# A change to a kernel

A Trainium2 kernel in Tile. Each change is traced through the code before it is run; then its result is given, and at the end why.

## The reference

~~~python
import math
import jax, jax.numpy as jnp
from jax import lax
import numpy as np
D_MODEL = 1024
BATCH = 1
SEQ = 512
DEPTH = 2
HEAD_DIM = 64
A_GROUPS = ((128, 1), (512, 4), (2048, 16))
A_HEADS_PER_GROUP = 4
A_HEADS = A_HEADS_PER_GROUP * len(A_GROUPS)
A_WIDTH = A_HEADS * HEAD_DIM
B_HEADS = D_MODEL // HEAD_DIM
B_WIDTH = B_HEADS * HEAD_DIM
N_A = DEPTH // 2
N_B = DEPTH - N_A
D_FF = 2816
CONV_W = 3
ROPE_DIM = HEAD_DIM // 4
ROPE_THETA = 500000.0
BLK = 128
EPS = 1e-6
NEG = -1e30
kernel_name = "yoco_dilated_fox_convffn_trunk"
def rms_norm(x, g):
    x32 = x.astype(jnp.float32)
    y = x32 * lax.rsqrt(jnp.mean(x32 * x32, axis=-1, keepdims=True) + EPS)
    return (y * g.astype(jnp.float32)).astype(x.dtype)
def rope_tables(T):
    pos = jnp.arange(T, dtype=jnp.float32)
    inv = ROPE_THETA ** (-jnp.arange(0, ROPE_DIM, 2, dtype=jnp.float32) / ROPE_DIM)
    ang = pos[:, None] * inv[None, :]
    return jnp.cos(ang), jnp.sin(ang)
def apply_rope(t, cos, sin):
    half = ROPE_DIM // 2
    c = cos[None, :, None, :].astype(t.dtype)
    s = sin[None, :, None, :].astype(t.dtype)
    x1 = t[..., :half]
    x2 = t[..., half:ROPE_DIM]
    return jnp.concatenate([x1 * c - x2 * s, x2 * c + x1 * s, t[..., ROPE_DIM:]], axis=-1)
def banded_attention(q, k, v, n_back):
    N, L, H, D = q.shape
    nb = L // BLK
    qb = q.reshape(N, nb, BLK, H, D)
    kb = k.reshape(N, nb, BLK, H, D)
    vb = v.reshape(N, nb, BLK, H, D)
    def with_prev(t):
        prev = jnp.pad(t[:, :-1], ((0, 0), (1, 0), (0, 0), (0, 0), (0, 0)))
        return jnp.concatenate([prev, t], axis=2)
    kc, vc = with_prev(kb), with_prev(vb)
    s = jnp.einsum('nbqhd,nbkhd->nbhqk', qb, kc).astype(jnp.float32) * (D ** -0.5)
    rel = (jnp.arange(BLK)[:, None] + BLK) - jnp.arange(2 * BLK)[None, :]
    band = (rel >= 0) & (rel <= n_back)
    has_prev = (jnp.arange(nb)[:, None, None] > 0) | (jnp.arange(2 * BLK)[None, None, :] >= BLK)
    mask = band[None] & has_prev
    s = jnp.where(mask[None, :, None], s, NEG)
    m = jnp.max(s, axis=-1, keepdims=True)
    p = jnp.exp(s - m)
    l = jnp.sum(p, axis=-1, keepdims=True)
    o = jnp.einsum('nbhqk,nbkhd->nbqhd', (p / l).astype(v.dtype), vc)
    lse = (m + jnp.log(l))[..., 0]
    return o.reshape(N, L, H, D), lse.transpose(0, 1, 3, 2).reshape(N, L, H)
def dilated_mixer(xn, w_qkv, w_o, cos, sin):
    B, T, _ = xn.shape
    qkv = xn @ w_qkv
    q, k, v = jnp.split(qkv, 3, axis=-1)
    q = apply_rope(q.reshape(B, T, A_HEADS, HEAD_DIM), cos, sin)
    k = apply_rope(k.reshape(B, T, A_HEADS, HEAD_DIM), cos, sin)
    v = v.reshape(B, T, A_HEADS, HEAD_DIM)
    G = A_HEADS_PER_GROUP
    outs, lses = [], []
    for g, (window, r) in enumerate(A_GROUPS):
        L = T // r
        Lp = -(-L // BLK) * BLK
        def gather(t):
            t = t[:, :, g * G:(g + 1) * G].reshape(B, L, r, G, HEAD_DIM)
            t = t.transpose(0, 2, 1, 3, 4).reshape(B * r, L, G, HEAD_DIM)
            return jnp.pad(t, ((0, 0), (0, Lp - L), (0, 0), (0, 0)))
        o, lse = banded_attention(gather(q), gather(k), gather(v), window // r)
        o = o[:, :L].reshape(B, r, L, G, HEAD_DIM).transpose(0, 2, 1, 3, 4).reshape(B, T, G, HEAD_DIM)
        lse = lse[:, :L].reshape(B, r, L, G).transpose(0, 2, 1, 3).reshape(B, T, G)
        outs.append(o)
        lses.append(lse)
    alpha = jax.nn.softmax(jnp.stack(lses, axis=0), axis=0)
    o = jnp.concatenate([outs[g] * alpha[g][..., None].astype(outs[g].dtype)
                         for g in range(len(A_GROUPS))], axis=2)
    return o.reshape(B, T, A_WIDTH) @ w_o
def fox_mixer(xn, w_q, w_o, k, v, c):
    B, T, _ = xn.shape
    q = (xn @ w_q).reshape(B, T, B_HEADS, HEAD_DIM)
    c_t = c.transpose(0, 2, 1)
    scale = HEAD_DIM ** -0.5
    outs = []
    for i in range(T // BLK):
        q0, q1 = i * BLK, (i + 1) * BLK
        s = jnp.einsum('bqhd,bkhd->bhqk', q[:, q0:q1], k[:, :q1]).astype(jnp.float32) * scale
        s = s + (c_t[:, :, q0:q1, None] - c_t[:, :, None, :q1])
        causal = jnp.arange(q0, q1)[:, None] >= jnp.arange(q1)[None, :]
        s = jnp.where(causal, s, NEG)
        p = jax.nn.softmax(s, axis=-1).astype(v.dtype)
        outs.append(jnp.einsum('bhqk,bkhd->bqhd', p, v[:, :q1]))
    o = jnp.concatenate(outs, axis=1)
    return o.reshape(B, T, B_WIDTH) @ w_o
def conv_ffn(xn, w_up, cw, cb, w_down):
    a = xn @ w_up
    T = a.shape[1]
    ap = jnp.pad(a, ((0, 0), (CONV_W - 1, 0), (0, 0)))
    a = sum(ap[:, j:j + T] * cw[j] for j in range(CONV_W)) + cb
    gate, val = jnp.split(a, 2, axis=-1)
    return (jax.nn.gelu(gate, approximate=True) * val) @ w_down
def setup_inputs(seed: int = 0) -> dict:
    key = jax.random.key(seed)
    ks = jax.random.split(key, 14)
    def nrm(k, shape, fan_in):
        return jax.random.normal(k, shape, jnp.float32) * fan_in ** -0.5
    return {
        "x": jax.random.normal(ks[0], (BATCH, SEQ, D_MODEL), jnp.float32),
        "norm_gains": 1.0 + 0.05 * jax.random.normal(ks[1], (DEPTH, 4, D_MODEL), jnp.float32),
        "w_qkv_a": nrm(ks[2], (N_A, D_MODEL, 3 * A_WIDTH), D_MODEL),
        "w_o_a": nrm(ks[3], (N_A, A_WIDTH, D_MODEL), A_WIDTH),
        "w_q_b": nrm(ks[4], (N_B, D_MODEL, B_WIDTH), D_MODEL),
        "w_o_b": nrm(ks[5], (N_B, B_WIDTH, D_MODEL), B_WIDTH),
        "kv_norm": 1.0 + 0.05 * jax.random.normal(ks[6], (D_MODEL,), jnp.float32),
        "w_kvf": nrm(ks[7], (D_MODEL, 2 * B_WIDTH + B_HEADS), D_MODEL),
        "b_f": 3.0 + 0.5 * jax.random.normal(ks[8], (B_HEADS,), jnp.float32),
        "w_up": nrm(ks[9], (DEPTH, D_MODEL, 2 * D_FF), D_MODEL),
        "conv_w": nrm(ks[10], (DEPTH, CONV_W, 2 * D_FF), CONV_W),
        "conv_b": 0.01 * jax.random.normal(ks[11], (DEPTH, 2 * D_FF), jnp.float32),
        "w_down": nrm(ks[12], (DEPTH, D_FF, D_MODEL), D_FF),
    }
def reference(x, norm_gains, w_qkv_a, w_o_a, w_q_b, w_o_b, kv_norm, w_kvf, b_f,
              w_up, conv_w, conv_b, w_down):
    B, T, _ = x.shape
    cos, sin = rope_tables(T)
    h = x
    k_sh = v_sh = c_sh = None
    for l in range(DEPTH):
        g = norm_gains[l]
        if l < N_A:
            mix = dilated_mixer(rms_norm(h, g[0]), w_qkv_a[l], w_o_a[l], cos, sin)
        else:
            if l == N_A:
                kvf = rms_norm(h, kv_norm) @ w_kvf
                k_sh = kvf[..., :B_WIDTH].reshape(B, T, B_HEADS, HEAD_DIM)
                v_sh = kvf[..., B_WIDTH:2 * B_WIDTH].reshape(B, T, B_HEADS, HEAD_DIM)
                log_f = jax.nn.log_sigmoid((kvf[..., 2 * B_WIDTH:] + b_f).astype(jnp.float32))
                c_sh = jnp.cumsum(log_f, axis=1)
            j = l - N_A
            mix = fox_mixer(rms_norm(h, g[0]), w_q_b[j], w_o_b[j], k_sh, v_sh, c_sh)
        h = h + rms_norm(mix, g[1])
        f = conv_ffn(rms_norm(h, g[2]), w_up[l], conv_w[l], conv_b[l], w_down[l])
        h = h + rms_norm(f, g[3])
    return h
_drawn_inputs = setup_inputs
def setup_inputs(seed=0):
    import zlib
    import numpy as np
    out = dict(_drawn_inputs(seed))
    spreads = {}
    factors = {'conv_b': 4.734}
    for name, (base, spread) in spreads.items():
        noise = np.random.default_rng([zlib.crc32(name.encode()), seed]).standard_normal(out[name].shape)
        drawn = base * np.exp(spread * noise) if base else spread * noise
        out[name] = __import__('jax').numpy.asarray(drawn.astype(out[name].dtype))
    for name, factor in factors.items():
        out[name] = (out[name] * factor).astype(out[name].dtype)
    return out
~~~

## The kernel

This version passes the check below. Parts that the changes do not touch are left out, as marked.

~~~python
from contextlib import ExitStack
from itertools import chain
import concourse.bass as bass
import concourse.tile as tile
from concourse import mybir
from concourse.masks import make_identity
from concourse._compat import with_exitstack
F32 = mybir.dt.float32
F32R = mybir.dt.float32r
BF16 = mybir.dt.bfloat16
AF = mybir.ActivationFunctionType
ALU = mybir.AluOpType
# ... lines 13 to 17 left out
DFF = 2816
NF = DFF // 128
# ... lines 20 to 22 left out
SEVEN = 4, 5, 7, 8, 10, 11, 13, 14, 16, 17, 19
ADDED = (6, 9, 12, 15, 18), (18,)
ND = NF // 2
LAST = 3
class Weights:
    def __init__(self, nc, new_raw, new_pair, pieces):
        self.nc, self.new_raw, self.new_pair, self.pieces = nc, new_raw, new_pair, pieces
        self.ahead, self.ahead_dma = 4, 2
# ... lines 31 to 67 left out
    def high_added(self):
        self.high(True)
        self.low_added()
    def split(self, n):
        while self.n_split < min(n, len(self.pieces)):
            self.high()
            self.low()
    def get(self):
        self.n_get += 1
        self.split(self.n_get + self.ahead - 1)
        return self.ready.pop(self.n_get - 1)
@with_exitstack
def trunk_kernel(ctx, tc, x, norm_gains, w_qkv_a, w_o_a, w_q_b, w_o_b, kv_norm, w_kvf, b_f,
                 w_up, conv_w, conv_b, w_down, rope, out):
    nc = tc.nc
    act, dve, pool, pe, sp = nc.scalar, nc.vector, nc.gpsimd, nc.tensor, nc.sync
# ... lines 84 to 124 left out
    dT = [tc.dram_tile([ND, 128, 2048], F32, name=f"dT{l}") for l in range(2)]
    def add_ffn(l):
        for c in range(NF):
            add_cols(w_up[l], c * 128)
            add_cols(w_up[l], DFF + c * 128)
        for j in range(ND):
# ... lines 131 to 133 left out
        add_rows(w_down[l], range(1, NF, 2))
# ... lines 135 to 156 left out
    W = Weights(nc, new_raw, lambda: t8([128, 2, 1024], F32R, name="w"), pieces)
    ctx.enter_context(tc.manual_schedule())
    h = cst.tile([128, NB, D], F32, name="h")
    def load_x(b):
        sp.dma_start(h[:, b, :], xv[b * 128:(b + 1) * 128, :])
    def load_gain(src, name):
        t = t4([128, D], name=name)
        sp.dma_start(t, bass.AP(tensor=src.tensor, offset=src.offset, ap=[[0, 128], [1, D]]))
# ... lines 165 to 168 left out
    sp.dma_start(g_row, norm_gains[0:1, 0, :])
# ... lines 170 to 183 left out
    sp.dma_start(rp, rope)
# ... lines 185 to 200 left out
    pool.affine_select(mask0[:, 0:128], mask0[:, 0:128], pattern=[[1, 128]], compare_op=ALU.is_ge,
                       fill=NEG, base=0, channel_multiplier=-1)
    pool.affine_select(mask0[:, 128:256], mask0[:, 128:256], pattern=[[-1, 128]], compare_op=ALU.is_ge,
                       fill=NEG, base=0, channel_multiplier=1)
# ... lines 205 to 239 left out
    class Mix:
# ... lines 241 to 244 left out
        def part(self, b, n, o, s, last):
# ... lines 246 to 252 left out
            elif n == 0:
# ... lines 254 to 259 left out
            r = small(1, "rs")
            dve.reciprocal(r, sd)
            for s in parts:
                dve.scalar_tensor_tensor(h[:, b, s], m[:, s], r, h[:, b, s], ALU.mult, ALU.add)
                if done is not None:
                    done(s)
    def new_xT(name):
        hi = [t8([128, 4, T], F32R, name=f"{name}h{i}") for i in range(2)]
        lo = [t8([128, 4, T], F32R, name=f"{name}l{i}") for i in range(2)]
        return hi, lo
    def transpose_in(b, xn, xT, between=None):
        pts = []
        for i in range(2):
            pt = bank([128, 4, 128], name="xt_ps")
            for k in range(4):
                pe.transpose(pt[:, k, :], xn[:, (4 * i + k) * 128:(4 * i + k + 1) * 128], ident)
            pts.append(pt)
        s = slice(b * 128, b * 128 + 128)
        for i, pt in enumerate(pts):
            if i and between is not None:
                between()
            hi, lo = xT[0][i], xT[1][i]
            act.copy(hi[:, :, s], pt)
            dve.tensor_tensor(lo[:, :, s], pt, hi[:, :, s].bitcast(F32), ALU.subtract)
    def xs(xT, kc, s):
        return xT[0][kc // 4][:, kc % 4, s], xT[1][kc // 4][:, kc % 4, s]
    def feat_mm(w, xT, o, s):
        wh, wl = (t.rearrange("p (k c) -> p k c", k=8) for t in w)
        for kc in range(KD):
            bh, bl = xs(xT, kc, s)
            mm3(o[:, s], wh[:, kc, :], wl[:, kc, :], bh, bl, kc == 0, kc == KD - 1)
    ALL, LO, HI = slice(0, 512), slice(0, 256), slice(256, 512)
    class Proj:
        def __init__(self, KC, R, get_act):
            self.KC, self.R, self.get_act = KC, R, get_act
            self.w, self.banks, self.done = {}, {}, set()
        def weight(self, kc):
            while len(self.w) <= kc:
                self.w[len(self.w)] = W.get()
            return self.w[kc]
        def step(self, kc, b, hf):
            ah, al = self.get_act(kc)
            w = self.weight(kc)
            s = slice(b * 128, b * 128 + 128)
            if kc == 0:
                self.banks[b, hf] = bank([128, 512], name="acc")
            mm3(self.banks[b, hf], ah[:, s], al[:, s], w[0][:, H2[hf]], w[1][:, H2[hf]], kc == 0, kc == self.KC - 1)
        def both(self, kc, b):
            if (kc, b) not in self.done:
# ... lines 309 to 321 stand in the diff
                    if b == 2:
                        hook()
                    for kc in range(n):
                        self.both(kc, b)
            for b in range(NB):
                for hf in range(2):
                    for i in range(self.R):
                        if b == 0 and hf == 0:
                            W.ahead = ahead + self.R - i
                        self.step(n + i, b, hf)
                    bd.half(b, hf, hf, self.banks[b, hf])
            W.ahead = 4
    class Boundary:
        order = (0, 1, 2, 3)
        narrow = False
        def __init__(self, gain_mix, gain_next, name):
            self.mix, self.gain_next, self.name = Mix(gain_mix), gain_next, name
            self.xn, self.r = {}, {}
            self.xT = None
        def half(self, i, n, hf, o):
            b = self.order[i]
            self.mix.half(b, n, hf, o)
            if n == 0:
                if i >= 2:
                    self.transpose(self.order[i - 2])
                if i >= 1:
                    self.norm(self.order[i - 1])
            else:
                self.mix.add(b)
        def norm(self, b):
            self.r[b] = rstd_h(b)
            self.xn[b] = normed(b, self.r[b], by_half(self.gain_next))
        def transpose(self, b):
            if self.xT is None:
                self.xT = new_xT(self.name)
            transpose_in(b, self.xn.pop(b), self.xT)
    class SharedBoundary(Boundary):
        order = (2, 3, 0, 1)
        def __init__(self, gain_mix, gains, name):
            super().__init__(gain_mix, None, name)
            self.gains = gains
        def half(self, i, n, hf, o):
            b = self.order[i]
            self.mix.half(b, n, hf, o)
            if (i, n) == (3, 0):
                self.transpose(self.order[1], lambda: self.norm(self.order[2]))
            elif n == 0 and i >= 1:
                self.norm(self.order[i - 1])
            if n == 1:
# ... lines 371 to 404 left out
    class Final:
# ... lines 406 to 409 left out
        def out(self, b):
            self.mix.add(b, H2, lambda s: sp.dma_start(outv[b * 128:(b + 1) * 128, s], h[:, b, s]))
# ... lines 412 to 419 left out
    def first_products(bd, n):
        bd.norm(3)
        outs = [bank([128, T], name="first") for _ in range(n)]
        ws = []
        for i, o in enumerate(outs):
            ws.append(W.get())
            feat_mm(ws[i], bd.xT, o, LO)
            if i == 0:
                bd.transpose(2)
            if i == 2:
                bd.transpose(3)
        for w, o in zip(ws, outs):
            feat_mm(w, bd.xT, o, HI)
        return outs
    def load_conv(l):
        rows = t2([44, 4, 128], name="cv_rows")
        for j in range(3):
            sp.dma_start(rows[:, j, :], conv_w[l, j].rearrange("(c p) -> c p", p=128))
        sp.dma_start(rows[:, 3, :], conv_b[l].rearrange("(c p) -> c p", p=128))
# ... lines 439 to 446 left out
    def down_sums(pairs, place, queue, lag, behind):
        live, n = [], len(pairs)
        for i in range(n + lag + behind):
            if i < n:
                l, j = pairs[i]
                a, b = place()
                live.append((a, b))
                r = w_down[l][j * 256:j * 256 + 256, :].rearrange("(c p) d -> c p d", p=128)
                sp.dma_start(a, r[0])
                sp.dma_start(b[:, 0:512], r[1, :, 512:1024])
                sp.dma_start(b[:, 512:1024], r[1, :, 0:512])
            if 0 <= i - lag < n:
                a, b = live[i - lag]
                dve.tensor_tensor(a[:, 0:512], a[:, 512:1024], a[:, 0:512], ALU.subtract)
                dve.tensor_tensor(a[:, 512:1024], b[:, 0:512], a[:, 512:1024], ALU.subtract)
                dve.tensor_tensor(b[:, 0:512], b[:, 0:512], a[:, 0:512], ALU.subtract)
                dve.tensor_tensor(b[:, 512:1024], b[:, 512:1024], b[:, 0:512], ALU.subtract)
            i -= lag + behind
            if i >= 0:
                l, j = pairs[i]
                for q, t in enumerate(live[i]):
                    queue.dma_start(dT[l][j, :, q * 1024:q * 1024 + 1024], t)
            yield
    def in_one():
# ... lines 471 to 474 left out
    def ffn(l, bd, cp, nxt, ahead):
        hD = tc.dram_tile([NF, 128, T], F32, name="hD")
        sD = tc.dram_tile([ND, 128, 256], F32, name="sD")
        hc = {}
        def taps(c, banks, between=None):
            bb = t4([128, 2, T], name="bb")
            for s, ch in ((0, c), (1, NF + c)):
# ... lines 482 to 511 left out
            dve.tensor_tensor(v[0][:, :, LO], v[0][:, :, HI], v[0][:, :, LO], ALU.subtract)
            dve.tensor_tensor(v[0][:, :, HI], v[1][:, :, HI], v[0][:, :, HI], ALU.subtract)
            yield
            dve.tensor_tensor(v[1][:, :, HI], v[1][:, :, HI], v[0][:, :, LO], ALU.subtract)
            dve.tensor_tensor(v[1][:, :, LO], v[1][:, :, LO], v[1][:, :, HI], ALU.subtract)
            yield
            for X, src in ((XA, v[0]), (XB, v[1])):
                X += [t8([128, 4, T], F32R, name="xsh"), t8([128, 4, T], F32R, name="xsl")]
                for k in (0, 2):
                    act.copy(X[0][:, k:k + 2], src[:, k:k + 2])
                    dve.tensor_tensor(X[1][:, k:k + 2], src[:, k:k + 2], X[0][:, k:k + 2].bitcast(F32), ALU.subtract)
                    yield
        halves, rest, late = {}, {}, []
        def split_pair(pair, src, n=1024):
            act.copy(pair[:, 0, :n], src)
            yield
            dve.tensor_tensor(pair[:, 1, :n], src, pair[:, 0, :n].bitcast(F32), ALU.subtract)
        def add_low(w, raw):
            act.activation(w[:, 1], raw, AF.Copy, scale=-1.0)
            pool.dma_start(w[:, 1], raw, accum_op=ALU.add)
        def sub_low(w, raw, n=1024):
            dve.tensor_tensor(w[:, 1, :n], raw, w[:, 0, :n].bitcast(F32), ALU.subtract)
        def weights_a(c):
            if c >= NF:
                return
            if c not in SEVEN:
                for i in range(2):
                    if c in ADDED[i]:
                        W.high_added()
                    else:
                        W.high()
                        W.low()
                    yield
                return
            r0, r1 = W.take(2)
            w = [t8([128, 2, 1024], F32R, name="w") for _ in range(2)]
            sa, sb = (t4([128, 1024], name="wsum") for _ in range(2))
            a11, a12, a21, a22 = r0[:, 0:512], r0[:, 512:1024], r1[:, 0:512], r1[:, 512:1024]
            act.copy(w[0][:, 0], r0)
            if c - 1 not in SEVEN:
                add_low(w[0], r0)
            dve.tensor_tensor(sa[:, 0:512], a11, a21, ALU.subtract)
            dve.tensor_tensor(sb[:, 0:512], a21, a22, ALU.add)
            yield
            dve.tensor_tensor(sa[:, 512:1024], sb[:, 0:512], a11, ALU.subtract)
            if c - 1 not in SEVEN:
                act.copy(w[1][:, 0], sa)
                add_low(w[1], sa)
            v = [t.rearrange("p s (q k c) -> p s q k c", q=2, k=4) for t in w]
# ... lines 561 to 567 stand in the diff
                act.copy(w1[:, 0], sa)
                sub_low(w0, r0)
            w = [t8([128, 2, 1024], F32R, name="w") for _ in range(2)]
            dve.tensor_tensor(sb[:, 512:1024], a12, sa[:, 512:1024], ALU.subtract)
            act.copy(w[1][:, 0, 0:512], a22)
            if c - 1 in SEVEN:
                sub_low(w1, sa)
            yield
# ... lines 576 to 583 stand in the diff
            v = [t.rearrange("p s (q k c) -> p s q k c", q=2, k=4) for t in w]
            halves[c].update(S1=v[0][:, :, 0], S4=v[0][:, :, 1], A22=v[1][:, :, 0])
            yield
        acts, one, two, raws, later2 = {}, {}, {}, {}, {}
        H = slice(0, 512), slice(512, 1024)
        a11, s1_, s3_, s2_ = (slice(i * 256, i * 256 + 256) for i in range(4))
        def pair_load(j):
            if j < ND:
                acts[j] = k = t8([128, 1024], name="dact")
                sp.dma_start(k[:, 0:512], hD[2 * j])
                sp.dma_start(k[:, s2_], hD[2 * j + 1, :, 256:512])
        def pair_sums(j):
            pair_load(j + 1)
            k = acts[j]
            dve.tensor_tensor(k[:, s3_], k[:, a11], k[:, s1_], ALU.subtract)
            dve.tensor_tensor(k[:, s1_], k[:, s1_], k[:, s2_], ALU.add)
            dve.tensor_tensor(k[:, s2_], k[:, s1_], k[:, a11], ALU.subtract)
            pool.dma_start(sD[j], k[:, s2_])
        def pair_highs(j):
            raws[j] = [*W.take(2), acts.pop(j)]
            one[j] = [t8([128, 2, 1024], F32R, name="w") for _ in range(3)]
            for w, r in zip(one[j], raws[j]):
                act.copy(w[:, 0], r)
        def pair_lows(j):
            for w, r in zip(one[j], raws.pop(j)):
                dve.tensor_tensor(w[:, 1], r, w[:, 0].bitcast(F32), ALU.subtract)
        def load_two(j):
            if j < ND:
                later2[j] = k, r4 = t4([128, 768], name="dact2"), t2([128, 512], name="dt4")
                sp.dma_start(k[:, 0:256], sD[j])
                sp.dma_start(k[:, 256:768], hD[2 * j + 1])
                sp.dma_start(r4, dT[l][j, :, 1536:2048])
        def pair_two(j):
            if j >= ND:
                return
            r1, = W.take(1)
            load_two(j + 1)
            k, r4 = later2.pop(j)
            w, ac = t8([128, 2, 1024], F32R, name="w"), t8([128, 2048], F32R, name="w")
            t4l = t2([128, 512], F32R, name="dt4l")
            act.copy(w[:, 0], r1)
            dve.tensor_tensor(k[:, 0:256], k[:, 256:512], k[:, 0:256], ALU.subtract)
            act.copy(ac[:, 1536:2048], r4)
            act.copy(ac[:, 0:768], k)
            dve.tensor_tensor(w[:, 1], r1, w[:, 0].bitcast(F32), ALU.subtract)
            dve.tensor_tensor(t4l, r4, ac[:, 1536:2048].bitcast(F32), ALU.subtract)
            dve.tensor_tensor(ac[:, 768:1536], k, ac[:, 0:768].bitcast(F32), ALU.subtract)
            av = ac[:, 0:1536].rearrange("p (s c) -> p s c", s=2)
            two[j] = (av[:, 0], av[:, 1]), (w[:, 0], w[:, 1]), (ac[:, 1536:2048], t4l)
# ... lines 633 to 661 left out
        def run(steps):
            for _ in steps:
                pass
        def down(nxt, ahead):
# ... lines 666 to 669 left out
            for j in range(1, ND - 2):
# ... lines 671 to 673 left out
                if j + 3 < ND:
# ... lines 675 to 677 left out
                elif j + 3 == ND:
# ... lines 679 to 682 left out
            for bp in range(2):
                for j in (ND - 2, ND - 1):
# ... lines 685 to 693 left out
            last = range(ND - LAST, ND)
            for j in range(2, ND - 2):
                for bp in range(2):
                    p_21(j, bp)
                if 2 <= j - 2 < ND - LAST - 2:
                    p_1(j - 2, 0)
                    p_1(j - 2, 1)
                    two.pop(j - 2)
                pair_two(j + 3)
            W.n_get += 3 * ND
            for i, b in enumerate(nxt.order):
                if ahead and i < 3:
                    W.split(W.n_split + 1)
                if b >= 2:
                    nxt.half(i, 0, 1, db[b, 1])
                    for j in range(ND - 2, ND):
                        p_21(j, b - 2)
                    nxt.half(i, 1, 0, db[b, 0])
                    for bp in range(2):
                        p_1(last[0] - 2 + i, bp)
                    if ahead and i == 1:
                        W.split(W.n_split + 1)
                    continue
                narrow = nxt.narrow and i == NB - 1
                for j in last:
                    p_11(j, b, slice(0, 256) if narrow else slice(0, 512))
                if narrow:
                    nxt.part(b, 0, db[b, 0][:, 0:256], 0)
                else:
                    nxt.half(i, 0, 0, db[b, 0])
                for j in last:
                    p_12(j, b)
                if not narrow:
                    nxt.half(i, 1, 1, db[b, 1])
                    continue
                nxt.part(b, 1, db[b, 1], 512)
                for j in last:
                    p_11(j, b, slice(256, 512))
                nxt.part(b, 2, db[b, 0][:, 256:512], 256)
        def half_mm(o, w, x, s, start):
            for k in range(4):
                mm3(o, w[:, 0, k, :], w[:, 1, k, :], x[0][:, k, s], x[1][:, k, s], start and k == 0, k == 3, True)
        def up(w, o, kcs):
            wh, wl = (t.rearrange("p (k c) -> p k c", k=8) for t in w)
            for kc in kcs:
                bh, bl = xs(xT, kc, ALL)
                mm3(o, wh[:, kc, :], wl[:, kc, :], bh, bl, kc == 0, kc == KD - 1)
        base = W.n_get
        first = first_products(bd, 4)
        xT = bd.xT
# ... lines 744 to 762 stand in the diff
                x11, x21, x22 = [(xT[0][i], xT[1][i], s) for i, s in ((0, LO), (1, LO), (1, HI))]
                if begun:
                    banks, s1, s17 = begun
                else:
                    banks = [bank([128, T], name="up") for _ in range(2)]
                    s1, s17 = (t2([128, 256], name="csum") for _ in range(2))
                s12 = t2([128, 256], name="csum")
                o1, o2, o3, o4 = banks[0][:, LO], banks[0][:, HI], banks[1][:, LO], banks[1][:, HI]
                def prod(o, a, x, start=False, w=w):
                    half_mm(o, w[a], x[0:2], x[2], start)
                def begin():
                    act.copy(s1, o1)
                    prod(o3, "S3", (*XA, HI), True)
                    dve.tensor_tensor(s17, o3, s1, ALU.add)
                    prod(o2, "S2", (*XB, HI))
                def join():
                    dve.tensor_tensor(s12, o2, s1, ALU.add)
                if begun:
                    prod(o2, "S2", (*XB, HI))
                    product()
                    join()
                    bb = taps(*before)
                else:
                    prod(o1, "A11", x11, True)
                    product()
                    bb = taps(*before, begin)
                    join()
                prod(o3, "A22", (*XB, LO))
                prod(o1, "A12", x21)
                prod(o2, "S1", (*XA, LO))
                next(steps, None)
                glu(before[0], bb)
                next(steps, None)
                if c + 1 in SEVEN:
                    next(steps, None)
                dve.tensor_tensor(o4, o2, s17, ALU.add)
                if c + 1 in SEVEN:
                    begun = ([bank([128, T], name="up") for _ in range(2)],
                             *(t2([128, 256], name="csum") for _ in range(2)))
                    b1, b3 = (o[:, LO] for o in begun[0])
                    prod(b1, "A11", x11, True, halves[c + 1])
                    act.copy(begun[1], b1)
                    prod(b3, "S3", (*XA, HI), True, halves[c + 1])
                else:
                    begun = W.get(), bank([128, T], name="up")
                    up(*begun, range(4))
                prod(o2, "S4", x22)
                if c + 1 not in SEVEN:
                    next(steps, None)
                dve.tensor_tensor(o3, o3, s12, ALU.add)
                if c + 1 in SEVEN:
                    late.pop()()
                    dve.tensor_tensor(begun[2], b3, begun[1], ALU.add)
                else:
                    next(steps, None)
                dve.tensor_tensor(o2, o2, s1, ALU.add)
            else:
                banks = [bank([128, T], name="up") for _ in range(1 if begun else 2)]
                if begun:
                    w, first = begun
                    banks = [first, *banks]
                for s in range(2):
                    if s == 0 and begun:
                        up(*begun, range(4, KD))
# ... lines 827 to 834 stand in the diff
                        next(steps, None)
                        glu(before[0], bb)
                        if c >= NF - 2:
                            pair_highs(c - NF + 2)
                            pair_sums(c - NF + 3)
                    next(steps, None)
                    for _ in range(3):
                        next(extra, None)
            if c + 1 not in SEVEN or c + 2 in SEVEN:
                run(steps)
            before = c, banks
            if c == NF - 3:
                pair_sums(0)
        post(*before, lambda: pair_lows(1))
        pair_highs(2)
        pair_sums(3)
        pair_lows(2)
        product()
        pool.dma_start(hD[NF - 1], hc.pop(NF - 1))
        down(nxt, ahead)
        W.ahead = 4
    st0 = sml.tile([128, 4, 8], F32, tag="st0", name="st0", bufs=1)
    st = sml.tile([128, 3, 4, 8], F32, tag="st", name="st", bufs=1)
    xT = new_xT("xa")
    xP = new_xT("xp")
    xn = {}
    def by_fourth(a, spec="p k (l r) -> p k r l"):
        return a.rearrange(spec, r=4)
    def reorder(*blocks):
        for i in range(2):
            for b in blocks:
                for part in range(2):
                    src = by_fourth(xT[part][i][:, :, b * 128:b * 128 + 128])
                    dst = xP[part][i].rearrange("p k (r l) -> p k r l", r=4)[:, :, :, b * 32:b * 32 + 32]
                    pool.tensor_copy(dst, src.bitcast(F32))
    def ax(g, b, kc):
        return xs(xP if g else xT, kc, slice(b * 128, b * 128 + 128))
    qks, qkT, PT, V = {}, {}, {}, {}
    def qk_post(g, b, o):
        if b == 0:
            qks[g] = t8([128, 4, 8, HD], name=f"qk{g}")
        qk = qks[g][:, b]
        act.copy(qk.rearrange("p a d -> p (a d)"), o)
        tu = t2([128, 2, 8, 16], name="tu")
        rb = 4 * min(g, 1) + b
        c2 = rp[:, rb, None, 0:16].to_broadcast([128, 8, 16])
        s_lo = rp[:, rb, None, 16:24].to_broadcast([128, 8, 8])
        s_hi = rp[:, rb, None, 24:32].to_broadcast([128, 8, 8])
        pool.tensor_tensor(tu[:, 0], qk[:, :, 0:16], c2, ALU.mult)
# ... lines 884 to 886 left out
    def qk_transpose(g, b):
# ... lines 888 to 899 left out
    def scores(g, b):
# ... lines 901 to 938 left out
    def stat_out():
        sp.dma_start(sd.rearrange("(b p) c -> p b c", p=128), st0)
    def stat_in():
        sp.dma_start(st[:, 0], sd.rearrange("(l r) c -> l r c", r=4))
# ... lines 943 to 993 left out
    def v_proj0(between):
        banks = []
        ws = [[t.rearrange("p (k c) -> p k c", k=4) for t in W.get()] for _ in range(2)]
        for b in range(4):
            if b % 2 == 0:
                banks.append(bank([128, 2, 256], name="v_ps"))
            for kc in range(KD):
                wh, wl = ws[kc // 4]
                ah, al = ax(0, b, kc)
                mm3(banks[b // 2][:, b % 2, :], ah, al, wh[:, kc % 4, :], wl[:, kc % 4, :],
                    kc == 0, kc == KD - 1)
            if b == 1:
                V[0] = t4([128, 4, 256], name="V0")
            if b % 2:
                act.copy(V[0][:, b - 1:b + 1, :], banks[b // 2])
                for f in between[b // 2]:
                    f()
    def later(f, *a):
        return lambda: f(*a)
    L = later
    W.ahead = 1
# ... lines 1015 to 1030 left out
    xn[0] = normed(0, rstd_shared(0), gain0)
    W.split(1)
    transpose0(0, L(W.split, 2))
    qk0(0, 0)
    W.high()
    r1 = rstd_h(1, W.low)
    qk0(0, 1)
    W.high()
    xn[1] = normed(1, r1, gain0)
    W.low()
    qk0(0, 2)
    transpose0(1)
    qk0(0, 3)
    norm0(2)
    qk_post(0, 0, qk_banks[0])
    qk0(1, 0, 1, 2)
    transpose0(2)
    dve.tensor_reduce(same, ident.rearrange("p (a c) -> p c a", c=4), axis=mybir.AxisListType.X, op=ALU.add)
    dve.tensor_scalar(same, same, -NEG, NEG, ALU.mult, ALU.add)
    dve.tensor_tensor(mask2.rearrange("p (a c) -> p a c", c=4),
                      mask0[:, 128:256].rearrange("p (a c) -> p a c", c=4),
                      same[:, None, :].to_broadcast([128, 32, 4]), ALU.add)
    norm0(3)
    qk0(1, 3)
    qk_post(0, 1, qk_banks[1])
    reorder(0, 1)
    qk0(2, 0, 1)
    transpose0(3)
    qk0(2, 2, 3)
    W.split(5)
    qk_post(0, 2, qk_banks[2])
    qk0(3, 0, 1, 2, 3)
    W.ahead = 4
    W.split(6)
    qk_post(0, 3, qk_banks[3])
    sums = down_sums([(1, 6), (1, 7)], in_two, sp, 1, 3)
    next(sums)
    reorder(2, 3)
    def wide_proj(g, name, post, between):
        banks = [bank([128, T], name=name) for _ in range(4)]
        for s in range(4):
            w = W.get()
            wh, wl = (t.rearrange("p (k c) -> p k c", k=2) for t in w)
            for b in range(4):
                for k in range(2):
                    kc = 2 * s + k
                    ah, al = ax(g, b, kc)
                    mm3(banks[b], ah, al, wh[:, k, :], wl[:, k, :], kc == 0, kc == KD - 1)
                if s == 3:
# ... lines 1080 to 1095 stand in the diff
        [L(p_transpose, 0, 2), L(next, sums)],
        [stat_out, L(p_transpose, 0, 3), L(next, sums)]])
    wide_proj(2, "qk_ps", qk_post, [
        [L(qk_transpose, 1, 0), L(qk_transpose, 1, 1), L(next, sums)],
        [L(qk_transpose, 1, 2), L(scores, 1, 0), L(scores, 1, 1)],
        [L(qk_transpose, 1, 3), L(p_transpose, 1, 0)],
        [L(scores, 1, 2), L(scores, 1, 3), L(p_transpose, 1, 1), stat_in]])
    W.ahead = 3
    wide_proj(1, "v_ps", v_post, [
        [L(qk_transpose, 2, 0), L(qk_transpose, 2, 1), L(p_transpose, 1, 2)],
        [L(qk_transpose, 2, 2), L(qk_transpose, 2, 3), L(scores, 2, 0), L(scores, 2, 1), L(p_transpose, 1, 3)],
        [L(scores, 2, 2), L(scores, 2, 3), L(p_transpose, 2, 0)],
        [factors, L(p_transpose, 2, 1), L(p_transpose, 2, 2), L(p_transpose, 2, 3)]])
    for g in range(2):
        for pr in range(2):
            pv(g, pr)
    weigh(0, 0)
    weigh(0, 1)
    combine(0, 0)
    pv(2, 0)
    pv(2, 1)
    weigh(1, 0)
    combine(0, 1)
    weigh(1, 1)
    combine(1, 0)
    weigh(2, 0)
    combine(1, 1)
    weigh(2, 1)
    rows = load_conv(0)
    grow = t2([16, 128], name="g_rows")
    sp.dma_start(grow[0:8, :], kv_norm.rearrange("(k p) -> k p", p=128))
    sp.dma_start(grow[8:16, :], norm_gains[1, 0].rearrange("(k p) -> k p", p=128))
    gcol = sml.tile([128, 16], F32, tag="gcol", name="gcol", bufs=1)
    cp = []
    def late():
        combine(2, 0)
        combine(2, 1)
        cp.append(conv_columns(rows))
        pg = bank([128, 16], name="g_ps")
        pe.transpose(pg, grow, ident[:16, :16])
        dve.tensor_copy(gcol, pg)
    bd = Boundary(load_gain(norm_gains[0, 1], "gain01"), load_gain(norm_gains[0, 2], "gain02"), "xb")
    Proj(6, 4, lambda kc: (OT[kc // 2][:, 0, kc % 2, :], OT[kc // 2][:, 1, kc % 2, :])).finish(bd, 4, late)
    wf = t2([128, 8, 16], name="wf")
    sp.dma_start(wf, w_kvf[:, 2048:2064].rearrange("(k p) c -> p k c", p=128))
    wfp = sml.tile([128, 8, 48], F32R, tag="wfp", name="wfp", bufs=1)
    dve.memset(wfp[:, :, 16:32].bitcast(F32), 0.0)
    dve.tensor_copy(wfp[:, :, 0:16], wf)
    dve.tensor_tensor(wfp[:, :, 32:48], wf, wfp[:, :, 0:16].bitcast(F32), ALU.subtract)
    bfc = sml.tile([16, 1], F32, tag="bfc", name="bfc", bufs=1)
    sp.dma_start(bfc, b_f.rearrange("(p o) -> p o", o=1))
    bd2 = SharedBoundary(load_gain(norm_gains[0, 3], "gain03"), gcol, "xk")
    ffn(0, bd, cp[0], bd2, 4)
# ... lines 1149 to 1209 left out
    down1 = down_sums([(1, j) for j in range(6)], in_two, pool, 1, 0)
# ... lines 1211 to 1214 left out
    W.ahead = 1
    for sp_, b in [(sp_, b) for b in bd2.order for sp_ in (0, 2)]:
# ... lines 1217 to 1222 left out
        if (sp_, b) == (0, second[0]):
            bd2.transpose(second[1])
            W.ahead = 3
        if b in second:
            W.split(min(W.n_split + 1, W.n_get + W.ahead))
# ... lines 1228 to 1231 left out
    next(down1)
    cks = {}
    def load_ck(j):
        t = t4([128, 2, T], name="ck")
        s = cd[2 * j:2 * j + 2, :]
        sp.dma_start(t, bass.AP(tensor=s.tensor, offset=s.offset, ap=[[0, 128], [T, 2], [1, T]]))
# ... lines 1238 to 1257 left out
    def q_low(j):
# ... lines 1259 to 1264 left out
        queue = sp if 0 < j < 7 else pool
# ... lines 1266 to 1269 left out
    for c in range(8):
# ... lines 1271 to 1276 left out
        if 1 <= c <= 5:
            next(gate)
        if c in (0, 1):
            next(down1)
        if c == 6:
            sp.dma_start(cd, c8)
# ... lines 1283 to 1288 left out
    for s in range(4):
        values(banks, value_weight(), s, range(4))
        next(down1, None)
        if s == 0:
            W.ahead = 2
# ... lines 1294 to 1296 left out
        elif s == 1:
            q_part(0, 2)
        elif s == 2:
# ... lines 1300 to 1306 left out
    def f_bias(j, i):
# ... lines 1308 to 1312 left out
        pool.affine_select(bias[:, :, n - 128:n], bias[:, :, n - 128:n], pattern=[[0, 2], [-1, 128]],
                           compare_op=ALU.is_ge, fill=NEG, base=0, channel_multiplier=1)
# ... lines 1315 to 1383 left out
    po = Proj(8, 4, lambda kc: (OTb[kc // 2][:, 0, kc % 2, :], OTb[kc // 2][:, 1, kc % 2, :]))
    wo = W.n_get + 7
    fill = [(kc, b) for b in range(2) for kc in range(4)]
    W.ahead, W.ahead_dma = 1, 1
    for i in range(3):
        q_part(1, i)
        if i == 0:
            W.split(W.n_get + 1)
    f_bias(0, 0)
    N = len(units)
    pv_next = 0
    for n in range(N + 3):
        live = n < N
        if live:
            j, i = units[n]
            if i == 0 and j + 1 < 8:
                load_ck(j + 1)
            s = f_scores(j, i)
        if 1 <= n <= N:
            f_norm(*units[n - 1])
        if live:
            f_exp(j, i, s)
            if n + 1 < N:
                f_bias(*units[n + 1])
            if i == 1:
                q_low(j + 1)
                if 2 <= j < 6:
                    W.minus()
                    W.low_added()
            if i == 2 and j < 2 or (j, i) >= (6, 2):
                W.low()
            if i == 3 and j:
                f_out_low(j - 1)
            q_part(j + 1 + (i > 0), (i + 3) % 4)
        if 2 <= n < N + 2:
            f_transpose(*units[n - 2])
        if n >= N + 3 - len(fill):
            po.both(*fill[n - N - 3 + len(fill)])
        if n % 4 == 2 or n == N:
            while pv_next < n - 2:
                ju, iu = units[pv_next]
                pv_next += 1
                f_pv(ju, iu)
                if iu == 3:
                    f_out_high(ju)
        if live and i == 0:
            q_high(j + 1)
        if live and (i == (j < 2) if j < 6 else (j, i) >= (6, 1) and W.n_split < wo + 4):
            W.high()
    f_out_low(7)
# ... lines 1434 to 1440 stand in the diff
_OUTS = [((1, 512, 1024), "float32")]
def _rope_table():
    import numpy as np
    inv = np.float32(500000.0) ** (-np.arange(0, 16, 2, dtype=np.float32) / np.float32(16))
    ang = np.arange(T, dtype=np.float32)[:, None] * inv.astype(np.float32)[None, :]
    c, s = np.cos(ang), np.sin(ang)
    t = np.concatenate([c, c, -s, s], axis=1).astype(np.float32)
    n = np.arange(T)
    g1 = n.reshape(128, 4).T.reshape(-1)
    return np.ascontiguousarray(t[np.concatenate([n, g1])].reshape(8, 128, 32).transpose(1, 0, 2))
def kernel(**inputs):
    import numpy as _np
    import concourse.bacc as _bacc
    import concourse.tile as _tile
    from concourse import mybir as _mybir
    from concourse.bass_utils import run_bass_kernel_spmd as _run
    nc = _bacc.Bacc("TRN2", target_bir_lowering=False, num_devices=1)
    arrays, args = {}, []
    vals = [(name, _np.ascontiguousarray(inputs[name])) for name in _INS] + [("rope", _rope_table())]
    for name, a in vals:
        arrays[f"in_{name}_dram"] = a
        args.append(nc.dram_tensor(f"in_{name}_dram", a.shape, _mybir.dt.from_np(a.dtype), kind="ExternalInput").ap())
    for i, (shape, dtype) in enumerate(_OUTS):
        dt = _mybir.dt.from_np(_np.dtype(dtype))
        args.append(nc.dram_tensor(f"out_{i}_dram", shape, dt, kind="ExternalOutput").ap())
    with _tile.TileContext(nc) as tc:
        trunk_kernel(tc, *args)
    r = _run(nc, [arrays], core_ids=[0])
    return r.results[0]["out_0_dram"]
~~~

## The check

Each version is built for the chip and then run in the instruction-level simulator with its race detector on. The run must end, and the outputs must be finite and agree with the reference within bounds. A version can fail by a data race, a semaphore race, a deadlock, NaN or inf, wrong values, a read of memory that it has not written, or a refusal by the build. The simulator fills memory that was never written with NaN and refuses most reads of bytes that still belong to an earlier tile. Tile gives a tile its slot at its first write; tiles of one tag take their slots in the order in which the code first writes them, while other ready work may be reordered; a deadlock over slots is found when the kernel is built.

## Change 1, to the kernel above

~~~diff
--- before.py
+++ after.py
@@ -309,13 +309,14 @@
                 self.done.add((kc, b))
                 for hf in range(2):
                     self.step(kc, b, hf)
-        def finish(self, bd, ahead, hook=None):
+        def finish(self, bd, ahead, hook=None, steps=iter(())):
             n = self.KC - self.R
             if hook is None:
                 for kc in range(n):
                     for b in range(NB):
                         self.both(kc, b)
                     self.w[kc] = None
+                    next(steps, None)
             else:
                 self.weight(n - 1)
                 for b in range(NB):
@@ -561,7 +562,7 @@
             halves[c] = dict(A11=v[0][:, :, 0], A12=v[0][:, :, 1], S3=v[1][:, :, 0], S2=v[1][:, :, 1])
             rest[c] = w, r0, a12, a22, sa, sb
         def weights_b(c):
-            if c not in SEVEN:
+            if c not in rest:
                 return
             (w0, w1), r0, a12, a22, sa, sb = rest.pop(c)
             if c - 1 in SEVEN:
@@ -576,8 +577,6 @@
             act.copy(w[0][:, 0], sb)
             if c - 1 in SEVEN:
                 late.append(lambda: sub_low(w[0], sb))
-            elif c == SEVEN[0]:
-                sub_low(w[0], sb)
             else:
                 add_low(w[0], sb)
             sub_low(w[1], a22, 512)
@@ -744,19 +743,20 @@
         extra = sums_in()
         next(extra)
         post(0, first[0:2])
+        next(extra)
         post(1, first[2:4])
         W.ahead = 1
-        W.split(base + 8)
+        W.split(base + 7)
+        W.high_added()
         steps = iter(())
         begun = None
         before = None
         for c in range(2, NF):
             if c == NF - 4:
                 pair_load(0)
-            if c == NF - 3:
-                sums = down_sums([(l, ND - 1), (1, 8 + l)], in_one, pool, 1, 0)
-                next(sums)
             steps = chain(steps, weights_b(c + 1), weights_a(c + 2))
+            if c + 2 == SEVEN[0]:
+                steps = chain(steps, weights_b(c + 2))
             if c in SEVEN:
                 w = halves.pop(c)
                 W.n_get += 2
@@ -827,8 +827,6 @@
                         begun = None
                     else:
                         up(W.get(), banks[s], range(KD))
-                    if c == NF - 2:
-                        next(sums)
                     if s == 0 and before:
                         product()
                         bb = taps(*before, (lambda: pair_lows(0)) if c == NF - 1 else None)
@@ -1080,16 +1078,16 @@
                     post(g, b, banks[b])
             for f in between[s]:
                 f()
-            next(down0)
+            next(down0, None)
     def v_post(g, b, o):
         if b == 0:
             for i in (1, 2):
                 V[i] = t4([128, 4, 256], name=f"V{i}")
         act.copy(V[1][:, b, :], o[:, 0:256])
         dve.tensor_copy(V[2][:, b, :], o[:, 256:512])
-    down0 = down_sums([(0, j) for j in range(10)], in_one, sp, 1, 1)
-    v_proj0([[L(qk_transpose, 0, 0), L(qk_transpose, 0, 1)],
-             [L(qk_transpose, 0, 2), L(qk_transpose, 0, 3), L(scores, 0, 0), L(scores, 0, 1), L(next, sums)]])
+    down0 = down_sums([*[(0, j) for j in range(ND)], (1, 8)], in_one, sp, 1, 1)
+    v_proj0([[L(qk_transpose, 0, 0), L(qk_transpose, 0, 1), L(next, down0)],
+             [L(qk_transpose, 0, 2), L(qk_transpose, 0, 3), L(scores, 0, 0), L(scores, 0, 1), L(next, sums), L(next, down0)]])
     wide_proj(1, "qk_ps", qk_post, [
         [L(p_transpose, 0, 0)],
         [L(scores, 0, 2), L(scores, 0, 3), L(p_transpose, 0, 1), L(next, sums)],
@@ -1434,7 +1432,7 @@
     W.ahead, W.ahead_dma = 4, 2
     cp = conv_columns(load_conv(1))
     bd = Boundary(load_gain(norm_gains[1, 1], "gain11"), load_gain(norm_gains[1, 2], "gain12"), "xc")
-    po.finish(bd, 4)
+    po.finish(bd, 4, steps=down_sums([(1, 9), (1, 10)], in_one, pool, 2, 0))
     ffn(1, bd, cp, Final(load_gain(norm_gains[1, 3], "gain13")), 0)
 _INS = ["x", "norm_gains", "w_qkv_a", "w_o_a", "w_q_b", "w_o_b", "kv_norm", "w_kvf", "b_f",
         "w_up", "conv_w", "conv_b", "w_down"]
~~~

### Trace

1. The diff in order.
   - `finish` gains `steps` and calls `next(steps, None)` once per kc.
   - `weights_b` tests `rest` instead of `SEVEN`.
   - The c == 4 low part of `sb` moves from `sub_low` (dve) to `add_low` (act plus an accumulating pool DMA).
   - `ffn` gains a second `next(extra)`, and `W.split(base + 8)` becomes `W.split(base + 7)` plus `W.high_added()`.
   - The in-ffn `down_sums` and its two `next(sums)` go, and `weights_b(4)` is chained at c = 2.
   - `wide_proj` uses `next(down0, None)`. `down0` covers twelve pairs and is stepped twice inside `v_proj0`.
   - `po.finish` receives a `down_sums` over (1, 9) and (1, 10).
   - Buffers touched include the tiles of `in_one`, those named "w" and "wsum", and DRAM `dT`.

2. Does `finish` run enough steps? `po = Proj(8, 4, ...)` gives n = 4, and `hook` is None, so four calls are made. `down_sums` with n = 2, lag = 2, behind = 0 runs `range(4)`.
   - Trip 0 loads (1, 9).
   - Trip 1 loads (1, 10).
   - Trip 2 does the four subtractions of (1, 9), then `i -= 2` gives 0 and stores it.
   - Trip 3 does the same for (1, 10).

   Both stores are issued before the fourth yield. The first `finish` call passes a hook, so its branch never touches `steps`. The shared default `iter(())` is empty, so sharing it is harmless.

3. Does `down0` drain? Twelve pairs with lag 1 and behind 1 make `range(14)`. The calls are two in `v_proj0` (one per `between` entry, at b = 1 and b = 3), then three `wide_proj` calls of four: 2 + 12 = 14. Trip 0 loads (0, 0). Trip 1 loads (0, 1) and subtracts (0, 0). Trip 2 loads (0, 2) and stores (0, 0). Trip 13 has i - 2 = 11, which stores (1, 8). `down0` is bound on the line before the `L(next, down0)` lists are built. The count is exact.

4. Is every row of `dT` still written before `down` reads it? For l = 0, j runs 0 to `ND` - 1 = 10 in `down0`. For l = 1, 0 to 5 come from `down1`, 6 and 7 from `sums`, 8 from `down0`, and 9 and 10 from `po.finish`. The removed generator handled (0, 10), (1, 8) in the first ffn and (1, 10), (1, 9) in the second. The union is unchanged and all of it precedes the ffn that needs it. The reads, such as `sp.dma_start(r4, dT[l][j, :, 1536:2048])`, are of a tile whose dependencies the framework tracks, so the changed queue (pool instead of sp) still gets a wait on completion. The Trainium skill on DMA says such a semaphore wait is the only ordering between DMAs, and nothing in the change bypasses it.

5. Is the arithmetic in place still right? The two halves of b are loaded swapped, and the same four dve lines are used. Only the lag differs, and `live[i - lag]` and `live[i]` follow it. At trip 2, `live[0]` is subtracted and then stored, in program order.

6. Could `high_added` process a piece too many? At entry n_get = base. Each `get` splits to n_get + ahead - 1, and `finish` leaves `W.ahead = 4`. Four gets in `first_products` reach base + 4 + 3 = base + 7. Inside `finish` the last four gets have ahead 8, 7, 6, 5 and n_get base - 3 to base, so each targets base + 4, below base + 7. Hence n_split is base + 7 when `W.split(base + 7)` runs, which does nothing, and `high_added` handles exactly the eighth piece. c = 2 consumes pieces 4 and 5, c = 3 consumes 6 and 7, and `weights_a(4)` takes 8 and 9 as before. The body of `high(True)` is left out. It is already called for the c values in `ADDED`, and `high_added` pairs it with `low_added`.

7. Is `weights_b` run once and on time? Generators are lazy.
   - At c = 2 the chain is `weights_b(3)` (3 not in `rest`, returns), `weights_a(4)`, `weights_b(4)`. c + 1 = 3 is not in `SEVEN`, so `run(steps)` finishes it at the end of c = 2.
   - At c = 3, `weights_b(4)` finds `rest` popped and returns. `weights_a(5)` follows, and `run(steps)` applies because 5 is in `SEVEN`.
   - At c = 4, `halves.pop(4)` has A11, A12, S3, S2, S1, S4 and A22.
   - Middle trip c = 5: `weights_b(6)` returns and `weights_a(7)` fills `rest`. At c = 6, `weights_b(7)` finds it.

   For later seven-members the chain order puts `weights_a(c)` before `weights_b(c)`, so the new test agrees with the old one. `late` is filled only for c - 1 in `SEVEN`, which is unchanged.

8. Is the `add_low(w[0], sb)` of c = 4 legal and ordered? `sb` is fully written by three dve halves before `act.copy(w[0][:, 0], sb)`. `act.activation(w[:, 1], raw, AF.Copy, scale=-1.0)` writes the negated value rounded to F32R, and the DMA adds the raw value, which leaves the remainder. The skill's DMA page allows accumulation only when issued from GpSimd, which `pool` is. It also warns that nothing protects the bytes between the accumulate's read and write; the activation precedes it and matmuls follow it on the same tracked tile, so both get waits. The same helper on the same kinds of tile already serves c = 7. The accuracy is that of the other split.

9. Is the second `next(extra)` safe? The printed tail of `sums_in` holds two bare yields and one yield in each of four copies, so the generator cannot be exhausted by the second call. Twelve `next(extra, None)` calls remain over c = 2 and 3, so `XA` and `XB` are completed before c = 4. The head of the generator is left out; its order against post(1) cannot be read.

10. Do slots run out? At c = 2 the two "w" tiles of `weights_b(4)` now come before c = 3. Counting `xT` 4, the `XA`/`XB` pairs 4, c = 2 and c = 3 weights 4, and c = 4 tiles 4 gives 16. The earlier peak at c = 3 was 4 + 4 + 2 + 4 + 2 = 16. By the end of c = 2 its products have been written, so its tiles can be released. In `po.finish` two pairs can be live, in a phase where the last products of each kc let its weight's tile be released; in `v_proj0` the stream starts two trips earlier. The pool sizes and `in_one` are left out, so no total can be formed; a slot cycle stays possible but unshown.

11. Weighing: no count or index fails, and every `dT` row has a writer. The riskiest new access is the pool store of `dT[1][10]` on the last of four `finish` steps, closed by `range(4)` against n = 4 and tracked reads. What remains is slot pressure in unseen pools. The forecast is that the version passes.

Verdict before the run: it passes the check (chance of passing: 75 in 100).

### Result

The version passed the check.

## Why change 1 passed

A near version produced NaN or inf:

~~~text
NonfiniteError: dT0_75 has 65536 nan elements, 100%
~~~

From that version to this one:

~~~diff
--- before.py
+++ after.py
@@ -1087,6 +1087,6 @@
         dve.tensor_copy(V[2][:, b, :], o[:, 256:512])
     down0 = down_sums([*[(0, j) for j in range(ND)], (1, 8)], in_one, sp, 1, 1)
-    v_proj0([[L(qk_transpose, 0, 0), L(qk_transpose, 0, 1)],
-             [L(qk_transpose, 0, 2), L(qk_transpose, 0, 3), L(scores, 0, 0), L(scores, 0, 1), L(next, sums)]])
+    v_proj0([[L(qk_transpose, 0, 0), L(qk_transpose, 0, 1), L(next, down0)],
+             [L(qk_transpose, 0, 2), L(qk_transpose, 0, 3), L(scores, 0, 0), L(scores, 0, 1), L(next, sums), L(next, down0)]])
     wide_proj(1, "qk_ps", qk_post, [
         [L(p_transpose, 0, 0)],
~~~

The easiest place to break was the number of `next(down0)` calls. The code decides it. `down_sums` runs `range(n + lag + behind)`. With `[*[(0, j) for j in range(ND)], (1, 8)]`, lag 1 and behind 1, that is 12 + 2 = 14 trips, and the store of pair i - 2 comes only on trip i.

Three `wide_proj` calls of four `s` each give 12 `next(down0, None)`. The two `L(next, down0)` in `v_proj0` bring it to 14. Trip 12 then stores (0, 10) and trip 13 stores (1, 8).

The near version lacks exactly those two entries. Its trips stop at 11, whose store is (0, 9). The rows (0, 10) and (1, 8) are loaded, since trips 10 and 11 ran, but never stored. The build does not complain, because an unfinished generator simply emits no more instructions.

The message names `dT0_75` with 65536 elements, all NaN. 128 × 512 = 65536, the size of `dT[l][j, :, 1536:2048]` read in `load_two`. The likely read is j = 10 in the first ffn, though other `dT` reads may stand in left-out lines. The missing (1, 8) would have met the second ffn later (not run).

The other counts also close: `sums` has 6 trips and 6 calls, and `finish` makes 4 calls for 4 trips.

On a chip. No chip run of this version is shown, and a pass in the simulator leaves that open.

The trace in hindsight. The forecast was right. Step 3 decided it: 2 + 12 = 14 calls for `range(14)`, the count that the near version misses. Step 4 added the union of rows.

Step 4 is false in "the changed queue (pool instead of sp)": (0, 10) and (1, 8) moved from `pool` to `sp`, and (1, 9) and (1, 10) stayed on `pool`. Step 5 is false in "Only the lag differs": for (0, 10) and (1, 8) the lag stays 1 and `behind` goes from 0 to 1; only (1, 9) and (1, 10) change their lag. Step 8 is false in "three dve halves": two printed lines write `sb`, columns 0:512 and 512:1024.

Step 9's completion of `XA` and `XB` rested on the left-out head of `sums_in`. Step 10's sum of 16 was partly guessed and rested on unseen pools. Step 6 leaned on the left-out body of `high`. The pass settles that this version builds and runs in the simulator, slots included.

To carry over. When work moves into a generator stepped by hand, compare the calls with its trips, lag and trailing stores included: a shortfall silently leaves the last rows unwritten.
